# A change to a kernel

A Trainium2 kernel in Tile. Each change is traced through the code before it is run; then its result is given, and at the end why.

## The inputs

From the reference program:

~~~python
D_MODEL = 1024
BATCH = 1
SEQ = 1024
DEPTH = 1
CHUNK = 64
N_LEFT_CHUNKS = 8
HEAD_DIM = 64
N_HEADS_A = 8
N_HEADS_B = 8
WIDTH_A = N_HEADS_A * HEAD_DIM
WIDTH_B = N_HEADS_B * HEAD_DIM
MIX_WIDTH = WIDTH_A + WIDTH_B
MAX_REL = 128
Q_BLOCK = 128
D_FF = 2816
CONV_WIDTH = 3
EPS = 1e-6
NEG_INF = -1e30
kernel_name = "hybrid_chunked_stickbreaking_convffn"
_drawn_inputs = setup_inputs
def setup_inputs(seed: int = 0) -> dict:
    key = jax.random.key(seed)
    ks = jax.random.split(key, 16)
    f32 = jnp.float32
    x = jax.random.normal(ks[0], (BATCH, SEQ, D_MODEL), f32)
    norm1_g = 1.0 + 0.02 * jax.random.normal(ks[1], (DEPTH, D_MODEL), f32)
    w_in = jax.random.normal(ks[2], (DEPTH, D_MODEL, 3 * MIX_WIDTH), f32) * D_MODEL ** -0.5
    rel_bias = 0.1 * jax.random.normal(ks[3], (DEPTH, N_HEADS_A, 2 * MAX_REL + 1), f32)
    norm_a_g = 1.0 + 0.02 * jax.random.normal(ks[4], (DEPTH, WIDTH_A), f32)
    norm_b_g = 1.0 + 0.02 * jax.random.normal(ks[5], (DEPTH, WIDTH_B), f32)
    w_out = jax.random.normal(ks[6], (DEPTH, MIX_WIDTH, D_MODEL), f32) * MIX_WIDTH ** -0.5
    norm2_g = 1.0 + 0.02 * jax.random.normal(ks[7], (DEPTH, D_MODEL), f32)
    w_ffn_in = jax.random.normal(ks[8], (DEPTH, D_MODEL, 2 * D_FF), f32) * D_MODEL ** -0.5
    conv_w = jax.random.normal(ks[9], (DEPTH, CONV_WIDTH, 2 * D_FF), f32) * CONV_WIDTH ** -0.5
    conv_b = 0.01 * jax.random.normal(ks[10], (DEPTH, 2 * D_FF), f32)
    w_ffn_out = jax.random.normal(ks[11], (DEPTH, D_FF, D_MODEL), f32) * D_FF ** -0.5
    final_g = 1.0 + 0.02 * jax.random.normal(ks[12], (D_MODEL,), f32)
    return {"x": x, "norm1_g": norm1_g, "w_in": w_in, "rel_bias": rel_bias,
            "norm_a_g": norm_a_g, "norm_b_g": norm_b_g, "w_out": w_out,
            "norm2_g": norm2_g, "w_ffn_in": w_ffn_in, "conv_w": conv_w,
            "conv_b": conv_b, "w_ffn_out": w_ffn_out, "final_g": final_g}
def setup_inputs(seed=0):
    import zlib
    import numpy as np
    out = dict(_drawn_inputs(seed))
    spreads = {}
    factors = {'norm_a_g': 5.319, 'norm_b_g': 5.129, 'norm2_g': 5.023, 'conv_b': 8.0, 'final_g': 2.887}
    for name, (base, spread) in spreads.items():
        noise = np.random.default_rng([zlib.crc32(name.encode()), seed]).standard_normal(out[name].shape)
        drawn = base * np.exp(spread * noise) if base else spread * noise
        out[name] = __import__('jax').numpy.asarray(drawn.astype(out[name].dtype))
    for name, factor in factors.items():
        out[name] = (out[name] * factor).astype(out[name].dtype)
    return out
~~~

## The kernel

This version passes the check below. Parts that the changes do not touch are left out, as marked.

~~~python
from collections import deque
from contextlib import ExitStack, contextmanager
import concourse.bass as bass
import concourse.tile as tile
from concourse import mybir
from concourse._compat import with_exitstack
from concourse.masks import make_identity, make_lower_triangular
F32 = mybir.dt.float32
F32R = mybir.dt.float32r
BF16 = mybir.dt.bfloat16
AF = mybir.ActivationFunctionType
ALU = mybir.AluOpType
AX = mybir.AxisListType
P = 128
T = 1024
D = 1024
KT = 8
G = 2
GW = 512
# ... lines 20 to 24 left out
RING = 7
POOL_I = (0, 3, 6)
T_SLOTS = {
    "t2": ("s0", "s1", "s2", "s3"), "t3": ("s11", "s6", "h1", "l1"), "t4": ("h2", "l2", "x4", "x5"),
}
# ... lines 30 to 36 stand in the diff
BEHIND_V = {"V": 1.0, "S": 5.0, "D": 7.0}
RATE_B, LEAD_B = 10.0, 4.0
RATES_A, LEAD_A = (11.0, 13.0, 13.0, 13.0), 6.5
LAG = 0.25
# ... lines 41 to 46 left out
ROW_STEP = 7
PATIENCE = 12
WARM = 10
TAIL_A = (6, 8, 4)
# ... lines 51 to 57 stand in the diff
@with_exitstack
def tile_hybrid_block(
    ctx: ExitStack,
    tc: tile.TileContext,
    xT: bass.AP,
    x_rows: bass.AP,
    consts: bass.AP,
# ... lines 65 to 70 left out
    outT: bass.AP,
):
    nc = tc.nc
    V, S, PE, GP = nc.vector, nc.scalar, nc.tensor, nc.gpsimd
    cp = ctx.enter_context(tc.tile_pool(name="cp", bufs=1))
    wp = ctx.enter_context(tc.tile_pool(name="wp", bufs=2))
    ps = ctx.enter_context(tc.tile_pool(name="ps", bufs=2, space=bass.MemoryType.PSUM))
    dp = ctx.enter_context(tc.tile_pool(name="dp", bufs=1, space=bass.MemoryType.DRAM))
    pools = {}
    @contextmanager
    def stage(name):
        with tc.tile_pool(
            name=f"{name}p", bufs=2, space=bass.MemoryType.PSUM, reuse_waits="tile"
        ) as pools["psum"]:
            with tc.tile_pool(name=f"{name}s", bufs=2, reuse_waits="tile") as pools["sbuf"]:
                yield
    def big(name):
        return pools["psum"].tile([P, 2 * GW], F32, tag="big", name=name)
    def zbank(name):
        return pools["psum"].tile([P, GW], F32, tag="z", name=name, bufs=4)
    def med(name):
        return ps.tile([P, GW], F32, tag="med", name=name)
    def pj(name):
# ... lines 94 to 103 stand in the diff
    GP.memset(ones, 1.0)
    eps = one("eps", "eps", shape=(P, 1))
    GP.memset(eps, EPS)
    def sub(out, a, b, eng=None):
        (eng or V).tensor_tensor(out=out, in0=a, in1=r32(b), op=ALU.subtract)
# ... lines 109 to 113 left out
            raw = wp.tile([P, D], F32, tag="wr", name=f"{name}_r", bufs=1)
# ... lines 115 to 120 left out
    def rows(g):
        return slice(g * GW, (g + 1) * GW)
    def mm3(outs, wh, wl, sl, mh, ml, first, last, groups=(0, 1)):
        for i, (w, t) in enumerate(((wh, mh), (wh, ml), (wl, mh))):
            for o, g in zip(outs, groups):
                PE.matmul(
                    o, w[:, sl], t[:, rows(g)],
                    start=first and i == 0, stop=last and i == 2,
                )
    def cols(k):
        return slice(k * P, (k + 1) * P)
    def root(r, sums, width):
        S.activation(r, sums, AF.Sqrt, bias=eps, scale=1.0 / width)
        V.reciprocal(r, r)
    def totals(sums, nc_, name):
        o = med(f"{name}_ms")
        for n, s in enumerate(sums):
            for c in range(nc_):
                PE.matmul(
                    o[:, 2 * c : 2 * c + 2], s[:, cols(c)], ones,
                    start=n == 0 and c == 0, stop=n == len(sums) - 1, skip_group_check=True,
                )
        return o[:, : 2 * nc_].rearrange("p (c u) -> p c u", u=2)[:, :, 0]
    def rstd(sums, c0, c1, width, rn, name):
        root(rn[:, c0:c1], totals(sums, c1 - c0, name), width)
    def across(ob, rn, c0, c1):
        for c in range(c0, c1):
            PE.transpose(ob[:, cols(c - c0)], rn[:, c : c + 1].to_broadcast([P, P]), ident)
    def spread(rn, c0, c1, rb, name):
        ob = med(f"{name}_rb")[:, : (c1 - c0) * P]
        across(ob, rn, c0, c1)
        S.copy(rb, ob)
    def hpair(k, name, tags=None):
        th, tl = tags or (f"h{k}", f"l{k}")
        return one(th, f"{name}h{k}", F32R), one(tl, f"{name}l{k}", F32R)
    rn1 = one("rn1", "rn1", shape=(P, 8))
    rn2 = one("rn2", "rn2", shape=(P, 8))
    rn3 = one("rn3", "rn3", shape=(P, 8))
    with tc.tile_pool(name="kp", bufs=2) as kp:
        def work(tag, name, dt=F32):
            return pools["sbuf"].tile([P, 2 * GW], dt, tag=tag, name=name)
        def half_work(tag, name, dt=F32, bufs=4):
            return pools["sbuf"].tile([P, GW], dt, tag=tag, name=name, bufs=bufs)
        def slot(k, name, dt=F32):
            return one(f"x{k}", name, dt, pool=cp if k < 8 else kp) if k < 8 else kp.tile(
# ... lines 166 to 196 left out
        def all_v():
# ... lines 198 to 202 left out
            def own(tag, dt=F32R, shape=(P, T)):
                return pools["sbuf"].tile(list(shape), dt, tag=tag, name=f"v_{tag}", bufs=1)
# ... lines 205 to 216 left out
            t2_low = area(wp.tile([P, D], F32R, tag="wr", name="t2l", bufs=1)) + [
                kp.tile([P, GW], F32R, tag="eb", name=f"t2l{i}") for i in range(2)
            ]
            t4_low = []
            row = area(kp.tile([P, D], F32, tag="rb", name="row", bufs=1))
# ... lines 222 to 460 left out
        class Flow:
            def __init__(self):
                self.now, self.free, self.chains = 0.0, dict.fromkeys("VSGDL", 0.0), []
            def add(self, *ops, after=(), behind=None, slack=0.0):
                c = Chain(ops, self.now + LAG + slack, after, behind, slack)
                self.chains.append(c)
                return c
            def start(self, c):
                if c.behind and not c.behind.begun or not all(a.done for a in c.after):
                    return None
                ready = max([c.t] + [a.t for a in c.after])
# ... lines 472 to 501 left out
            def need(self, *chains):
                self.emit(*chains)
                self.now = max([self.now] + [c.t for c in chains])
# ... lines 505 to 507 left out
        def on_v(n, do, own="V"):
            return own, n / 960 + 0.075, 0.09, do
        def on_s(n, do):
            return "S", n / 1200 + 0.1, 0.1, do
# ... lines 512 to 593 left out
                        t = pools["sbuf"].tile([P, T], F32R, tag=tag, name=f"{what}_{self.n}", bufs=1)
# ... lines 595 to 597 left out
                        l = pools["sbuf"].tile([P, GW], F32R, tag="c", name=f"{what}l_{self.n}", bufs=1)
# ... lines 599 to 607 left out
        flow, raw_chains = Flow(), {}
# ... lines 609 to 661 left out
        A, B = slice(0, 64), slice(64, 128)
# ... lines 663 to 701 left out
        def project_qk(n):
            for what in ("q", "k") if n > 4 else ("k",):
# ... lines 704 to 709 left out
                for i, (g, k) in enumerate(steps):
# ... lines 711 to 722 left out
                    last = count[g] == KT
# ... lines 724 to 750 left out
        HS = (A, B)
        class BlockB:
# ... lines 753 to 792 left out
                    self.at[h] = pools["sbuf"].tile(
                        [P, T + P], F32, tag="pt", name=f"t{self.nm}_{h}"
                    )
# ... lines 796 to 805 left out
            def output(self, yy):
# ... lines 807 to 809 left out
                for j in range(nk):
                    for h in range(2):
                        off = (i + j) * P + h * 64
# ... lines 813 to 830 left out
        class BlockA:
# ... lines 832 to 836 left out
            def scores(self, h):
# ... lines 838 to 840 left out
                bias, qs, nm = bias_of[p][0], cols(i), f"a{p}_{i}_{h}"
                s, mine = bigs.get(f"s{nm}")
# ... lines 843 to 847 left out
                elif nk == 1:
# ... lines 849 to 854 left out
                for o, k0, kw in regions:
                    PE.matmul(o, q[:, qs], k[:, k0 : k0 + kw], start=True, stop=False)
                    PE.matmul(o, q[:, qs], l[:, k0 : k0 + kw], start=False, stop=True)
                    flow.work(kw / 1200 + 0.03)
                bb = bias[:, h, :] if nk > 1 else bias[:, h, :P]
                if not h:
                    self.st = kp.tile([P, 6], F32, tag="st", name=f"st{nm}", bufs=4)
                st = self.st
                pr = pools["sbuf"].tile([P, 5 * P], F32, tag="ws", name=f"p{nm}", bufs=3)
# ... lines 864 to 871 left out
                def top():
                    V.tensor_reduce(
                        out=st[:, h : h + 1], in_=full, axis=AX.XY if nk == 5 else AX.X, op=ALU.max,
# ... lines 875 to 877 left out
                self.chain[h] = flow.add(
                    on_v(2 * P + 100 * (nk == 5), mask),
                    on_v(w, top),
                    on_s(w + 170, lambda: S.activation(
                        po, full, AF.Exp, bias=st[:, h : h + 1], accum_out=st[:, 2 + h : 3 + h]
                    )),
                    after=[bias_of[p][1]],
                )
                if h:
                    self.scale = flow.add(
                        on_v(8, lambda: V.reciprocal(st[:, 4:6], st[:, 2:4])), after=self.chain
                    )
                mine.append(self.chain[h])
            def turn(self, h):
                nk, nm = self.nk, f"a{self.p}_{self.i}"
                m = min(nk, 4)
                ready(self.chain[h])
                odd = self.i % 2
                if not h and not odd:
                    pts[self.p] = pools["sbuf"].tile([P, 2, 10, P], F32, tag="pt", name=f"pt{nm}", bufs=1)
                pt = self.pt = pts[self.p]
# ... lines 899 to 904 stand in the diff
                        PE.transpose(tp[:, cols(b)], self.pr[src][:, cols(c)], ident)
                    flow.work(0.109 * len(parts))
                    w = len(parts)
                    tp = tp[:, : w * P].rearrange("p (b c) -> p b c", c=P)
# ... lines 909 to 920 stand in the diff
                ready(*self.turned, *mate.turned)
                parts = [(i + u, pt[:, :, 2 * u : 2 * u + 2, :], slice(0, 2 * P)) for u in range(1, min(mate.nk, 4) + 1)]
                parts.append((i, pt[:, :, 0, :], slice(0, P)))
                if mate.nk == 5:
                    parts.append((i + 5, pt[:, :, 1, :], slice(P, 2 * P)))
                for j, (c, t, q) in enumerate(parts):
                    for h in range(2):
                        PE.matmul(
                            yy[HS[h], q], v[:, c * P + h * 64 : c * P + (h + 1) * 64], t[:, h],
                            start=j == 0, stop=j == len(parts) - 1, skip_group_check=True,
# ... lines 931 to 937 stand in the diff
            for c in range(4):
                PE.matmul(
                    o[:, 2 * c : 2 * c + 2], sums[:, cols(c)], ones,
                    start=c == 0, stop=True, skip_group_check=True,
                )
            flow.work(0.9)
            o = o[:, :8].rearrange("p (c u) -> p c u", u=2)[:, :, 0]
            if extra:
                op = on_v(4, lambda: V.tensor_tensor(out=out, in0=out, in1=o, op=ALU.add))
            else:
                op = on_v(4, lambda: V.tensor_copy(out, o))
            mine.append(flow.add(op, after=extra))
            return mine[0]
        def flow_root(r, after):
            return flow.add(
                on_s(1300, lambda: S.activation(r, r, AF.Sqrt, bias=eps, scale=1.0 / 512)),
# ... lines 954 to 956 left out
        def flow_spread(rn, g, rb, name):
            ob, mine = meds.get(f"{name}_rb")
            across(ob, rn, 4 * g, 4 * g + 4)
            flow.work(0.44)
            mine.append(flow.add(on_s(GW, lambda: S.copy(rb, ob))))
            return mine[0]
        def prepare_b(g):
            r = rows(g)
            for i in range(4, 8):
                if g == 0:
                    yh[i], yl[i] = hpair(i, "y")
                def begin(i=i):
                    for t, x in zip(spill[i - 4], (yh[i], yl[i])):
                        nc.sync.dma_start(r32(x[:, r]), t[:, r])
                yb_chains[i, g] = flow.add(load(512, begin), after=[spilled[i - 4]])
        def out_part(wh, wl, base, d, g, name):
            o, mine = pjs.get(f"{name}_{d}_{g}")
            for k in range(base, base + 4):
# ... lines 975 to 979 left out
                if c:
                    flow.need(c)
                off = (k - base) * 256 + (d % 2) * P
                mm3([o], wh, wl, slice(off, off + P), yh[k], yl[k], k == base, k == base + 3, (g,))
# ... lines 984 to 986 left out
            x = x2[d][:, rows(g)]
            rb, rb_chains = rb_of[base]
            scaled = flow.add(
                on_v(GW, lambda: V.tensor_tensor(out=o, in0=o, in1=rb[:, rows(g)], op=ALU.mult)),
# ... lines 991 to 998 left out
        def load_x2(d):
            x2[d] = one(X2_TAGS[d], f"x2_{d}")
            x2_chains[d] = flow.add(load(512, lambda: nc.sync.dma_start(x2[d], xT[d])))
# ... lines 1002 to 1012 left out
        rb1 = kp.tile([P, T], F32, tag="rb", name="rb1", bufs=1)
        at = {"qk": -1, "av": -1}
        zs, bs = Banks(zbank, flow.need, 4), Banks(med, flow.need)
        eb_last = [None, None]
        def product(o, own, left, what, start=True):
# ... lines 1018 to 1028 left out
        def out_in_place(n, what, t, r, after):
            x = {}
            def scale():
# ... lines 1032 to 1046 left out
        def copy_chain(do, after=()):
# ... lines 1048 to 1050 left out
        def early(n):
            own = ahead[n]
# ... lines 1053 to 1115 left out
        def first_query():
            own = ahead[0]
# ... lines 1118 to 1123 left out
            for g in range(G):
                o, mine = zs.get(f"q4_{g}")
                for k in range(KT):
                    mm3([o], lead["h"], lead["l"], cols(k), hh[k], hl[k], k == 0, k == KT - 1, (g,))
                    flow.work(0.68)
                    if (g, k) == (0, 3):
                        for i in range(2):
                            ob, his = zs.get(f"rb1_ob{i}")
# ... lines 1132 to 1163 left out
        def ready(*chains):
            for c in chains:
                while not c.done or c.t > flow.now + 0.3:
                    us = next(fill, None)
                    if us is None:
                        break
                    done[0] += us
            flow.need(*chains)
        def need(n):
            advance()
            while n not in qk_chains:
                c = next(fill)
                if c is not None:
                    done[0] += c
                advance()
            if n not in v_of:
                raise RuntimeError("v was not asked for")
# ... lines 1181 to 1187 left out
        def finish_b(n, y):
            gain, parts = c1(C_GY + 4 + n), []
# ... lines 1190 to 1207 left out
            ops = [on_s(GW, lambda r=r: S.activation(y[:, r], y[:, r], AF.Square)) for r in halves]
            if n:
                ops.append(on_g(T, lambda: GP.tensor_tensor(out=yb_of[0], in0=yb_of[0], in1=y, op=ALU.add)))
            spilled[n] = flow.add(*ops, after=sum(parts, []) + spilled[n - 1 : n], slack=SLACK)
        with stage("b"):
            b_acts = [pools["sbuf"].tile([P, T], F32, tag=f"b{i}", name=f"acts{i}", bufs=1) for i in range(3)]
            first = pools["sbuf"].tile([P, T], BF16, tag="first", name="first", bufs=1)
            GP.memset(first, 0.0)
# ... lines 1216 to 1222 left out
            for b in range(len(items) + 3):
                cur, h = items[b] if b < len(items) else (None, 0)
                step = (RATE_B / 16 if cur else DRAIN) / (1.5 if b < 2 else 3)
                if cur:
                    n = cur.n
                    if n not in yb_of:
                        need(n)
                        ready(*qk_chains[n])
                        yb_of[n] = kp.tile([P, T], F32, tag=f"y{(0, 1, 2, 1)[n]}", name=f"y{n}", bufs=1)
                        at["qk"] = n - 1
                    cur.scores(h)
# ... lines 1234 to 1238 left out
                if ending:
                    pair, ending = ending, []
                    n = pair[0].n
                    if pair[0].i == ORDER_B[0]:
                        ready(*v_chains[n])
                    yy, mine = meds.get(f"y{pair[0].nm}")
                    i0, i1 = sorted(o.i for o in pair)
                    for o in pair:
                        o.output(yy[:, cols(o.i == i1)])
                    def copy(y=yb_of[n], yy=yy, i0=i0, i1=i1):
                        S.copy(
                            y.rearrange("p (c t) -> p c t", t=P)[:, i0 : i1 + 1 : i1 - i0, :],
                            yy[:, : 2 * P].rearrange("p (c t) -> p c t", t=P),
                        )
                    mine.append(flow.add(on_s(2 * P, copy)))
                    y_chains.setdefault(n, []).append(mine[0])
                    if pair[-1].i == ORDER_B[-1]:
# ... lines 1256 to 1258 left out
                        finish_b(n, yb_of[n])
# ... lines 1260 to 1266 left out
            flow.drain()
        a_stage = stage("a")
        a_stage.__enter__()
        blocks = [BlockA(p, i) for p in range(4) for i in range(KT)]
# ... lines 1271 to 1279 stand in the diff
            def copy():
                if i % 4 == 1:
                    yq_of[p] = kp.tile([P, GW], F32, tag="sq", name=f"yq{p}_{i}", bufs=1)
                V.tensor_tensor(
                    out=yq_of[p][:, (i % 4 - 1) * P : (i % 4 + 1) * P], in0=yy[:, : 2 * P],
                    in1=x["t"][:, : 2 * P], op=ALU.mult,
                )
# ... lines 1287 to 1290 left out
            c = fs.chain(on_s(2 * P, spread), on_v(2 * P, copy), then=yq_chains, slack=0.0)[1]
            mine.append(c)
            yq_chains[0] = c
            if i % 4 == 1:
                return
            if i == 3:
                yh[p] = kp.tile([P, T], F32R, tag=f"y{p}", name=f"yh{p}", bufs=1)
                if p < 2:
                    yl[p] = work("wq", f"yl{p}", F32R)
                else:
                    yl[p] = kp.tile([P, T], F32R, tag="v", name=f"yl{p}", bufs=4)
                if p == 0:
                    sq_of[0] = kp.tile([P, T], F32, tag="y3", name="sq_a", bufs=1)
            gain, yhr, ylr, sq = c1(C_GY + p), yh[p][:, r], yl[p][:, r], sq_of[0][:, r]
            def low():
                V.scalar_tensor_tensor(
                    out=ylr, in0=yq_of[p], scalar=gain, in1=r32(yhr), op0=ALU.mult, op1=ALU.subtract
                )
            ops = [
                on_s(GW, lambda: S.activation(yhr, yq_of[p], AF.Copy, scale=gain)),
# ... lines 1311 to 1317 stand in the diff
        for b in range(len(blocks) + 2):
            cur = blocks[b] if b < len(blocks) else None
            turning = blocks[b - 1] if 0 <= b - 1 < len(blocks) else None
            ending = blocks[b - 2] if 0 <= b - 2 < len(blocks) else None
            step = (cur.cost * RATES_A[cur.p] if cur else DRAIN) / 4
            if b == len(blocks):
                at["qk"] = 7
            if cur and cur.i == 0:
                n, p = cur.n, cur.p
                at["qk"] = n - 1
                need(n)
                ready(*qk_chains[n])
            advance()
            if cur and cur.i == 4 and cur.p < 3:
                need(cur.n + 1)
            if b in (2, 3):
                g = b - 2
                rn_chains["b", g] = flow_totals(yb_of[0][:, rows(g)], f"nb_{g}", rn2[:, 4 * g : 4 * g + 4])
                if g == 1:
                    rn_chains["b"] = flow_root(rn2, [rn_chains["b", g] for g in range(G)])
            if cur and cur.p == 0 and cur.i in (3, 6):
                load_v(cur.i // 3 + 5)
            if cur and cur.i == 2:
                if cur.p < 3:
                    load_bias(cur.p + 1)
                if cur.p == 1:
                    flow.need(rn_chains["b"])
                    rbb = kp.tile([P, T], F32, tag="v", name="rbb", bufs=4)
# ... lines 1346 to 1355 stand in the diff
                if ending and h == 0 and ending.i % 2:
                    if ending.i == 1:
                        ready(*v_chains[ending.n])
# ... lines 1359 to 1361 left out
                    for j in range(2):
                        blocks[b - 3 + j].spread(yy[:, cols(2 + j)])
# ... lines 1364 to 1371 left out
        for _ in range(TAIL_A[0]):
# ... lines 1373 to 1376 left out
        for _ in w_missed:
# ... lines 1378 to 1381 left out
        done_a = flow_root(rn3, [rn_chains["a", g] for g in range(G)])
        rba = kp.tile([P, T], F32, tag="rb", name="rba", bufs=1)
        for _ in range(TAIL_A[1]):
            next(fill, None)
        flow.need(done_a)
        rba_chains = []
        rb_of[0] = rba, rba_chains
        for g in range(G):
            for _ in range(TAIL_A[2]):
                next(fill, None)
            rba_chains.append(flow_spread(rn3, g, rba[:, rows(g)], f"na_{g}"))
        for _ in fill:
# ... lines 1394 to 1397 left out
        def norm_part(d, r, accs, pool, name):
            x2_part(x2, d, r, accs, pool, name)
        def x2_part(x2, d, r, accs, pool, name, sq=None):
            own = KT - len(accs)
            if d == 0 or d > own:
                S.activation(accs[max(d - own, 0)], x2[d][:, r], AF.Square)
            else:
                if sq is None:
                    sq = pool.tile([P, GW], F32, tag="sq", name=f"{name}_sq{d}", bufs=1)
                sq = sq[:, : r.stop - r.start]
                S.activation(sq, x2[d][:, r], AF.Square)
# ... lines 1409 to 1415 stand in the diff
            rstd(accs[g], 4 * g, 4 * g + 4, D, rn1, f"n2_{g}")
            yield
            ob = med(f"n2_{g}_rb")
            across(ob, rn1, 4 * g, 4 * g + 4)
            low = []
            for i, k in enumerate(K_ORDER[g]):
                if g == 0:
                    hp2[k] = hpair(k, "h2", H2_TAGS.get(k))
                f, (h, l) = x2[k][:, r], (t[:, r] for t in hp2[k])
                V.scalar_tensor_tensor(
                    out=f, in0=f, scalar=c1(C_G2 + k), in1=ob, op0=ALU.mult, op1=ALU.mult
# ... lines 1427 to 1431 left out
                if i == KT - 1:
# ... lines 1433 to 1438 left out
            S.copy(up_w[ct][0], up_r[ct])
        def first_low(ct):
            sub(up_w[ct][1], up_r[ct], up_w[ct][0])
# ... lines 1442 to 1448 stand in the diff
                    for ct in (0, NF):
                        nc.sync.dma_start(up_r[ct], w_up[ct])
                if g == 0 and d % 2 == 0:
# ... lines 1452 to 1459 left out
                if first is not None:
                    first_high(first)
                nc.sync.dma_start(x2_d[d][:, rows(g)], x2[d][:, rows(g)])
# ... lines 1463 to 1473 stand in the diff
        def minus(out, a, b, eng):
            eng.tensor_tensor(out=out, in0=a, in1=b, op=ALU.subtract)
        def plus(out, a, b, eng):
            eng.tensor_tensor(out=out, in0=a, in1=b, op=ALU.add)
        def piece(src, name, eng=None):
            h, l = [fp.tile([P, GW], F32R, tag=t, name=f"{name}{t}", bufs=RING) for t in ("ph", "pl")]
# ... lines 1480 to 1489 left out
        class Left:
# ... lines 1491 to 1505 left out
            def make(self, what, eng=None):
# ... lines 1507 to 1509 left out
                elif what == "s2":
                    minus(g[:, lo], v[:, lo], g[:, lo], eng or V)
                elif what == "s4":
# ... lines 1513 to 1515 left out
            def high(self, what):
                h, l = [
                    fp.tile([P, GW], F32R, tag=t, name=f"u{what}_{self.f}{t}", bufs=RING)
# ... lines 1519 to 1527 left out
        def combine(what, k):
            a, b, t1 = x2[k], x2[k + 4], raw_t1(k)
# ... lines 1530 to 1537 left out
        def combine_all(what):
            low = None
            for k in range(4 if what == "t4" else 0):
                minus(x2[k + 4][:, lo], x2[k + 4][:, lo], x2[k + 4][:, hi], V)
# ... lines 1542 to 1557 left out
        def product(o, f, left, what, start=True):
            wh, wl = up_p[f].pop(left)
            for k in range(4):
                bh, bl = right(what, k)
                for i, (w, t) in enumerate(((wh, bh), (wh, bl), (wl, bh))):
                    PE.matmul(
                        o, w[:, cols(k)], t, start=start and k == 0 and i == 0,
                        stop=k == 3 and i == 2, skip_group_check=True,
                    )
        class Finish:
# ... lines 1568 to 1571 left out
            def first(self, w):
# ... lines 1573 to 1575 left out
                S.activation(t, self.c[w], AF.Identity, bias=c1(C_CB + ct), scale=c1(C_W2 + ct))
            def taps(self, w):
                ct, o, t = self.ct(w), self.c[w], self.t[w]
                for lag, c in ((1, C_W1), (2, C_W0)):
                    V.scalar_tensor_tensor(
                        out=t[:, : T - lag], in0=o[:, lag:], scalar=c1(c + ct),
                        in1=t[:, : T - lag], op0=ALU.mult, op1=ALU.add,
# ... lines 1583 to 1585 left out
            def gate(self):
                V.tensor_tensor(out=self.t["v"], in0=self.t["v"], in1=self.t["g"], op=ALU.mult)
                nc.sync.dma_start(act_d[self.f], self.t["v"])
        def up_first():
            o = {(g, ct): zbank(f"u{ct}_{g}") for g in range(G) for ct in (0, NF)}
            c = {f: (at("s7", f"cg{f}"), at("s8", f"cv{f}")) for f in (0,)}
# ... lines 1592 to 1597 stand in the diff
                w1[n] += [piece(raws[n][:, r], f"up1_{n}{i}") for i, r in enumerate(halves)]
            def plain(o, w, k, g, first, last, r=None):
                wh, wl = w
                for i, (a, t) in enumerate(((wh, 0), (wh, 1), (wl, 0))):
                    PE.matmul(
                        o, a[:, cols(k if r is None else r)], hp2[k][t][:, rows(g)],
                        start=first and i == 0, stop=last and i == 2,
                    )
# ... lines 1606 to 1612 stand in the diff
                        next(norms[1])
                    plain(o[0, ct], up_w[ct], k, 0, k == 0, k == KT - 1)
                    n += 1
                S.copy(c[0][ct // NF][:, lo], o[0, ct])
# ... lines 1617 to 1622 left out
            for i, k in enumerate(K_ORDER[1]):
                for ct in (0, NF):
                    plain(o[1, ct], up_w[ct], k, 1, i == 0, i == KT - 1)
# ... lines 1626 to 1641 left out
            def product_1(n, bank):
                os = [bank(f"u1_{n}{g}") for g in range(G)]
                for k in range(KT):
                    for g in range(G):
                        plain(os[g], w1[n][k // 4], k, g, k == 0, k == KT - 1, k % 4)
                return lambda: [S.copy(c[1][n][:, rows(g)], os[g]) for g in range(G)]
# ... lines 1648 to 1800 left out
        def prepare_down(entry):
# ... lines 1802 to 1804 left out
            a, b, nm = None, None, f"{p}_{i}"
# ... lines 1806 to 1853 left out
        ready = iter([(i, p) for _, i, p in entries])
        steps = {}
        def step_down():
            e = next(ready, None)
# ... lines 1858 to 1868 left out
        waiting = []
        def freed(i, p):
# ... lines 1871 to 1877 left out
            elif i == 5 and p in (5, 6):
# ... lines 1879 to 1890 left out
        def last_down(chunk, x2):
            accs = [
                at(where[1 + i // 2, 2 + i % 2], f"n3_acc{i}") for i in range(4)
            ]
            res = [
                at(where[7, i], f"res{i}").rearrange("p (d t) -> p d t", d=4) for i in range(2)
            ]
            sqs = [at(where[8, i], f"n3_sq{i}") for i in range(2)]
            def final(c0, c_end):
# ... lines 1900 to 1925 stand in the diff
                        todo.pop(0)
            todo = []
            for c0, c_end in LAST:
                sl = slice(c0 * P, c_end * P)
                for d in range(KT):
                    o = (med if d % 2 else pj)(f"dnl_{d}_{c0}")[:, : (c_end - c0) * P]
                    for n, f in enumerate(chunk):
                        (wh, wl), (xh, xl) = last_w[f], last_x[f]
                        for i, (w, t) in enumerate(((wh, xh), (wh, xl), (wl, xh))):
                            PE.matmul(
# ... lines 1936 to 1945 stand in the diff
                    elif d in (2, 3, 4):
                        go(1)
                todo.append(final(c0, c_end))
# ... lines 1949 to 1959 stand in the diff
                load_up(f + 2)
            left = Left(f + 1) if f + 1 < NF else None
            if left:
                def after(n):
                    pass
            else:
                for n, slot in enumerate(("wr", "h0", "s4", "s5")):
                    load_down(0, n, slot)
                def after(n):
# ... lines 1969 to 1976 left out
                    if n == 3:
                        for p, slot in zip(range(1, 5), ("x6", "x7", "x0", "x1")):
                            load_down(p, 2, slot)
                        for p, slot in zip(range(1, 5), ("x2", "x3", "h3", "l3")):
# ... lines 1981 to 1985 left out
        for d, slot in enumerate(("h4", "l4", "h5", "l5", "h6", "l6", "h7", "l7")):
# ... lines 1987 to 1989 left out
        for n, (c, i, p) in enumerate(entries):
            ps_ = CHUNKS[c]
            if p == ps_[0]:
                if i == 2:
                    bank[c, i] = bank[c, 0]
                elif i in (3, 6):
# ... lines 1996 to 2008 left out
            for m in range(4):
                for j, (w, t) in enumerate(((wh, xh), (wh, xl), (wl, xh))):
                    PE.matmul(
                        o[m], w[:, cols(m)], t,
                        start=i in (0, 1, 4, 5) and p == ps_[0] and j == 0,
                        stop=p == ps_[-1] and j == 2, skip_group_check=True,
# ... lines 2015 to 2030 left out
        with tc.manual_schedule(engines={V.engine, GP.engine}):
            last_down([2 * NP, 2 * NP + 1], x2n)
    pe_order.__exit__(None, None, None)
def _layout(inputs):
    import numpy as np
    def a(name):
        return np.asarray(inputs[name])
    def cols(v):
        return v.reshape(-1, P).T
    def tiles(w):
        k, n = w.shape
        return w.reshape(k // P, P, n // P, P).transpose(2, 1, 0, 3).reshape(n // P, P, k)
    w_in = a("w_in")[0]
    w_v = np.concatenate([w_in[:, 2560:3072], w_in[:, 1024:1536]], axis=1)
    w_out = a("w_out")[0].reshape(2, 4, P, 4, 2 * P)[::-1].transpose(0, 3, 2, 1, 4).reshape(8, P, D)
    w_v = w_v.reshape(8, P, D)
    rel = a("rel_bias")[0]
    idx = np.clip(np.arange(2 * P)[None, :] - np.arange(P)[:, None], -P, P) + P
    conv_w = a("conv_w")[0]
# ... lines 2050 to 2057 stand in the diff
    )
    return {
        "xT": a("x")[0, ::-1].T.reshape(KT, P, T),
        "x_rows": a("x")[0, ::-1].reshape(KT, P, D),
        "consts": consts,
        "toep": rel[:, idx].transpose(1, 0, 2),
# ... lines 2064 to 2069 left out
def kernel(**inputs):
# ... lines 2071 to 2075 left out
    for name, v in _layout(inputs).items():
        v = _np.ascontiguousarray(v)
        arrays[f"in_{name}_dram"] = v
        args.append(
            nc.dram_tensor(f"in_{name}_dram", v.shape, mybir.dt.from_np(v.dtype), kind="ExternalInput").ap()
        )
    out = nc.dram_tensor("out_0_dram", (KT, P, T), F32, kind="ExternalOutput").ap()
# ... lines 2083 to 2086 left out
~~~

## The check

Each version is built for the chip and then run in the instruction-level simulator with its race detector on. The run must end, and the outputs must be finite and agree with the reference within bounds. A version can fail by a data race, a semaphore race, a deadlock, NaN or inf, wrong values, a read of memory that it has not written, or a refusal by the build. The simulator fills memory that was never written with NaN and refuses most reads of bytes that still belong to an earlier tile. Tile gives a tile its slot at its first write; tiles of one tag take their slots in the order in which the code first writes them, while other ready work may be reordered; a deadlock over slots is found when the kernel is built. The race detector takes semaphore waits and drains, with what follows from them, as order. Queue order serves between TensorE's matmuls and transposes, except in the row-tile case below; on another engine it does not order a compute instruction's write after an earlier compute instruction's read, whatever the distance. It also counts as data races, when nothing orders them, two engines on one PSUM bank and 32-partition quadrant, reads included; two matmuls from different row tiles of one tiling mode into one bank and quadrant; and two Pool instructions in which different Q7 cores both read or both write the same 16 partitions, the cores being counted from each operand's start partition. A wait on an engine's compute instruction covers its earlier compute instructions. Most reads of SBUF or PSUM bytes last written under another tensor's name are refused, padding included.

## Change 1, to the kernel above

~~~diff
--- before.py
+++ after.py
@@ -30,7 +30,8 @@
 CHUNKS = (range(5), range(5, 10))
 LAST = ((0, 3), (3, 6), (6, 8))
 ORDER_B = (7, 0, 6, 1, 5, 2, 4, 3)
-POOL_D = {3: (2,), 6: (6, 7), 8: (2, 4)}
+POOL_D = {3: (2,), 6: (6, 7)}
+ENDS = ((0, 0), (4, 0), (2, 1), (6, 0))
 BACK, BACK_STEP = 1.0, 0.6
 BEHIND_V = {"V": 1.0, "S": 5.0, "D": 7.0}
 BACK, BACK_STEP = 1.0, 0.6
@@ -51,7 +52,7 @@
 X2_TAGS = ("h1", "l1", "h2", "l2", "x4", "x5", "h0", "l0")
 LATE_W = ("wo6", "wo7")
 H2_TAGS = {0: ("x6", "x7"), 1: ("x0", "x1"), 2: ("x2", "x3")}
-C_G1, C_G2, C_GY, C_GF, C_W0, C_W1, C_W2, C_CB, C_TB = 0, 8, 16, 24, 32, 76, 120, 164, 208
+C_G1, C_G2, C_GY, C_GF, C_TB, C_W0, C_W1, C_W2, C_CB = 0, 8, 16, 24, 32, 40, 84, 128, 172
 C_N = 216
 def r32(ap):
     return ap.bitcast(F32)
@@ -94,10 +95,12 @@
         return ps.tile([P, GW], F32, tag="pj", name=name)
     def one(tag, name, dt=F32, shape=(P, T), pool=cp):
         return pool.tile(list(shape), dt, tag=tag, name=name)
-    cst = one("cst", "cst", shape=(P, C_N))
-    nc.scalar.dma_start(cst, consts[:, :C_N])
+    cst = one("cst", "cst", shape=(P, C_W0))
+    nc.scalar.dma_start(cst, consts[:, :C_W0])
+    conv = {}
     def c1(off):
-        return cst[:, off : off + 1]
+        t, off = (cst, off) if off < C_W0 else (conv["t"], off - C_W0)
+        return t[:, off : off + 1]
     ident = one("ident", "ident", shape=(P, P))
     make_identity(nc, ident)
     ones = one("ones", "ones", shape=(P, 2))
@@ -899,6 +902,13 @@
                 turns = [(f"{h}", pt[:, h, 3 * odd : 3 * odd + 2 * m - 1 : 2, :], [(h, b) for b in range(m)])]
                 if h and nk == 5:
                     turns.append(("2", pt[:, :, 1 if odd else 8, :], [(b, 4) for b in range(2)]))
+                if h:
+                    if not odd:
+                        shares[self.p] = pools["sbuf"].tile([P, 2, 2, 64], F32, tag="sh", name=f"sh{nm}", bufs=1)
+                    o, share = shares[self.p][:, odd], self.st[:, 4:6].rearrange("p (h c) -> p h c", c=1)
+                    self.share = o, flow.add(
+                        on_s(P, lambda o=o: S.copy(o, share.to_broadcast([P, 2, 64]))), after=[self.scale]
+                    )
                 for name, o, parts in turns:
                     tp, mine = meds.get(f"tp{nm}_{name}")
                     for b, (src, c) in enumerate(parts):
@@ -909,12 +919,9 @@
                     mine.append(flow.add(on_s(w * P, lambda o=o, tp=tp: S.copy(o, tp))))
                     self.turned += mine
             def spread(self, rr):
-                flow.need(self.scale)
-                for h in range(2):
-                    PE.matmul(
-                        rr[HS[h], :], self.st[:, 4 + h : 5 + h].to_broadcast([P, 64]), ident,
-                        start=True, stop=True, skip_group_check=True,
-                    )
+                o, wide = self.share
+                flow.need(wide)
+                PE.transpose(rr, o.rearrange("p h c -> p (h c)"), ident)
                 flow.work(0.11)
             def output(self, yy, mate):
                 i, v, pt = self.i, v_of[self.n], self.pt
@@ -931,7 +938,7 @@
                         )
                     flow.work(0.109 * (q.stop - q.start) / P)
                 flow.work(0.15)
-        pts, x2, yh, yl, yb_of, yq_of, bias_of = {}, {}, {}, {}, {}, {}, {}
+        shares, pts, x2, yh, yl, yb_of, yq_of, bias_of = {}, {}, {}, {}, {}, {}, {}, {}
         rb_of, sq_of, y_chains, x2_chains, yb_chains = {}, {}, {}, {}, {}
         def flow_totals(sums, name, out, extra=()):
             o, mine = meds.get(f"{name}_ms")
@@ -1271,9 +1278,10 @@
         run(LEAD_A)
         last_sum, rn_chains, yq_chains = {}, {}, [None]
         def add_last(g):
-            flow.need(yq_chains[0])
+            own = yq_of[3] if g else sq_of[0][:, rows(0)]
+            flow.need(last_sum[3, g])
             rn_chains["a", g] = flow_totals(
-                yq_of[3], f"na{g}", rn3[:, 4 * g : 4 * g + 4], [rn_chains["a", g]]
+                own, f"na{g}", rn3[:, 4 * g : 4 * g + 4], [rn_chains["a", 1]] if g else ()
             )
         def collect(p, i, yy, mine):
             r, ops = rows(i // 4), []
@@ -1311,7 +1319,7 @@
                 on_v(GW, low, "VL"),
                 on_s(GW, lambda: S.activation(yq_of[p] if p else sq, yq_of[p], AF.Square)),
             ]
-            if 0 < p < 3:
+            if 0 < p < 3 or p and not r.start:
                 ops.append(on_g(GW, lambda: GP.tensor_tensor(out=sq, in0=sq, in1=yq_of[p], op=ALU.add)))
             yq_chains[0] = flow.add(*ops, after=[c])
             last_sum[p, i // 4] = yq_chains[0]
@@ -1346,10 +1354,9 @@
                     rb_of[4] = rbb, [
                         flow_spread(rn2, g, rbb[:, rows(g)], f"nb_{g}") for g in range(G)
                     ]
-            if cur and cur.p == 3 and cur.i in (3, 4):
-                g = cur.i - 3
-                ready(last_sum[2, g])
-                rn_chains["a", g] = flow_totals(sq_of[0][:, rows(g)], f"na_{g}", rn3[:, 4 * g : 4 * g + 4])
+            if cur and cur.p == 3 and cur.i == 4:
+                ready(last_sum[2, 1])
+                rn_chains["a", 1] = flow_totals(sq_of[0][:, rows(1)], "na_1", rn3[:, 4:8])
             for h in range(2):
                 if cur:
                     cur.scores(h)
@@ -1409,7 +1416,7 @@
                 GP.tensor_tensor(out=accs[0], in0=accs[0], in1=sq, op=ALU.add)
         wa = []
         acc0 = kp.tile([P, 2 * GW], F32, tag="v", name="n2_acc0", bufs=4)
-        accs = {0: [acc0[:, rows(i)] for i in range(2)]}
+        accs = {0: [acc0[:, rows(0)]]}
         hp2 = [None] * KT
         def second_norm(g):
             r = rows(g)
@@ -1442,7 +1449,7 @@
         for g in range(G):
             if g == 1:
                 at1 = wp.tile([P, 2 * GW], F32, tag="wr", name="n2_at1", bufs=1)
-                accs[1] = [at1[:, rows(i)] for i in range(2)]
+                accs[1] = [at1[:, rows(0)]]
             for d in range(KT):
                 if (g, d) == (0, 5):
                     up_r = {ct: kp.tile([P, D], F32, tag="v", name=f"up{ct}_r", bufs=4) for ct in (0, NF)}
@@ -1463,11 +1470,12 @@
                 norm_part(d, rows(g), accs[g], kp, f"n2_{g}")
                 if first is not None:
                     first_low(first)
-                for _ in range((0, (1, 1, 1, 1, 1, 1, 1, 2)[d])[g]):
+                for _ in range((0, (0, 1, 1, 1, 1, 1, 2, 2)[d])[g]):
                     next(norms[0])
         a_stage.__exit__(None, None, None)
     with stage("ffn"):
         fp = pools["sbuf"]
+        conv["t"] = fp.tile([P, C_N - C_W0], F32, tag="conv", name="conv", bufs=1)
         def at(slot, name, dt=F32):
             pool = wp if slot == "wr" else fp if slot[0] == "s" else cp
             return pool.tile([P, T], dt, tag=slot, name=name, bufs=1)
@@ -1592,6 +1600,7 @@
             raws = [at(t, f"up1_r{i}") for i, t in enumerate(("s9", "s10"))]
             for t, ct in zip(raws, (1, NF + 1)):
                 nc.sync.dma_start(t, w_up[ct])
+            nc.sync.dma_start(conv["t"], consts[:, C_W0:C_N])
             load_up(2)
             w1 = [[], []]
             def weights1(n):
@@ -1606,7 +1615,7 @@
             n = 0
             for ct in (0, NF):
                 for k in range(KT):
-                    if n == 5:
+                    if n == 6:
                         next(norms[1])
                         weights1(0)
                     if n >= 10:
@@ -1900,26 +1909,37 @@
                 sl = slice(c0 * P, c_end * P)
                 last = accs[: {3: 1, 6: 2, 8: 4}[c_end]]
                 rstd([a[:, sl] for a in last], c0, c_end, D, rn2, f"n3_{c0}")
+                if c_end == KT:
+                    for d in range(4, KT):
+                        gain(d)
                 yield
                 n = (c_end - c0) * P
                 ob = zbank(f"n3_{c0}_rb")[:, :n]
                 across(ob, rn2, c0, c_end)
                 rb = fp.tile([P, GW], F32, tag="eb", name=f"n3_{c0}_rbs", bufs=1)[:, :n]
                 S.copy(rb, ob)
+                if c_end == KT:
+                    for a, g in ENDS:
+                        y = res[a // 4][:, a % 4 : a % 4 + 2, :]
+                        f = (rb if g else ob).rearrange("p (o t) -> p o t", o=1).to_broadcast([P, 2, n])
+                        (GP if g else V).tensor_tensor(out=y, in0=y, in1=f, op=ALU.mult)
+                        nc.sync.dma_start(outT[a : a + 2, :, sl].rearrange("d p t -> p d t"), y)
+                    return
                 pool_d = POOL_D[c_end]
                 for d in range(KT) if c_end == 6 else sorted(range(KT), key=lambda d: d not in pool_d):
-                    x = x2[d][:, sl]
-                    y = res[d // 4][:, d % 4, :] if c_end == KT else x
+                    x = y = x2[d][:, sl]
                     if d in pool_d:
                         GP.tensor_tensor(out=y, in0=x, in1=rb, op=ALU.mult)
                     else:
                         V.scalar_tensor_tensor(
                             out=y, in0=x, scalar=c1(C_GF + d), in1=ob, op0=ALU.mult, op1=ALU.mult
                         )
-                    if c_end < KT:
-                        nc.sync.dma_start(outT[d][:, sl], y)
+                    nc.sync.dma_start(outT[d][:, sl], y)
                     if d not in pool_d:
                         yield
+            def gain(d):
+                y = res[d // 4][:, d % 4, :]
+                S.activation(y, y, AF.Copy, scale=c1(C_GF + d))
             def go(steps):
                 for _ in range(steps):
                     while todo and next(todo[0], 1):
@@ -1936,10 +1956,14 @@
                                 o, w[:, cols(d)], t[:, sl], start=n == 0 and i == 0,
                                 stop=n == len(chunk) - 1 and i == 2,
                             )
-                    V.tensor_tensor(out=x2[d][:, sl], in0=x2[d][:, sl], in1=o, op=ALU.add)
+                    y = x2[d][:, sl] if c_end < KT else res[d // 4][:, d % 4, :]
+                    V.tensor_tensor(out=y, in0=x2[d][:, sl], in1=o, op=ALU.add)
                     last = accs[: {3: 1, 6: 2, 8: 4}[c_end]]
-                    x2_part(x2, d, sl, [a[:, sl] for a in last], None, f"n3_{c0}", sqs[d % 2][:, :GW])
-                    if d in POOL_D[c_end]:
+                    x2_part({d: y}, d, slice(0, y.shape[1]), [a[:, sl] for a in last], None, f"n3_{c0}", sqs[d % 2][:, :GW])
+                    if c_end == KT:
+                        if d < 4:
+                            gain(d)
+                    elif d in POOL_D[c_end]:
                         S.activation(x2[d][:, sl], x2[d][:, sl], AF.Copy, scale=c1(C_GF + d))
                     if c_end < KT:
                         go((d > 1) + 2 * (d == KT - 1))
@@ -1949,11 +1973,6 @@
             go(3)
             next(todo[-1])
             go(20)
-            for i in range(4):
-                nc.sync.dma_start(
-                    outT[2 * i : 2 * i + 2, :, sl].rearrange("d p t -> p d t"),
-                    res[i // 2][:, 2 * (i % 2) : 2 * (i % 2) + 2, :],
-                )
         done = up_second(up_first())
         for f in range(3, NF):
             if f + 2 < NF:
@@ -2050,8 +2069,8 @@
     consts = np.concatenate(
         [
             cols(a("norm1_g")[0]), cols(a("norm2_g")[0]), cols(a("norm_a_g")[0]),
-            cols(a("norm_b_g")[0]), cols(a("final_g")), cols(conv_w[0]), cols(conv_w[1]),
-            cols(conv_w[2]), cols(a("conv_b")[0]), np.broadcast_to(rel[:, -1], (P, 8)),
+            cols(a("norm_b_g")[0]), cols(a("final_g")), np.broadcast_to(rel[:, -1], (P, 8)),
+            cols(conv_w[0]), cols(conv_w[1]), cols(conv_w[2]), cols(a("conv_b")[0]),
             np.zeros((P, GW), np.float32),
         ],
         axis=1,
~~~

### Trace

1. Inventory of the hunks.
 - `POOL_D` loses entry 8 and `ENDS` is added.
 - The constants are reordered; `cst` shrinks to 40 columns, and a 176-column `conv` tile appears in the ffn stage.
 - `turn`/`spread`: new tag `sh` (bufs=1, [P,2,2,64]), an S copy, and one transpose instead of two matmuls. `shares` dict.
 - `add_last`: group 0 totals come from `sq_of[0]`, group 1 from `yq_of[3]` plus `rn_chains["a", 1]`. `collect`: the GP add into `sq` also runs for p=3 on rows(0). The early totals remain for g=1 only.
 - Second norm: one accumulator per group, new `next(norms[0])` counts, and `n == 6` in `up_first`.
 - `last_down`: the last column chunk goes straight into `res`, with gains on S, `ENDS` products and DMAs.
 - `_layout`: order of the columns.

2. Constants. 8+8+4+4+8 = 32, so `C_TB` = 32. Adding 8 gives `C_W0` = 40. Each conv row has 5632/128 = 44 columns: 84, 128, 172, end 216 = `C_N`. `_layout` concatenates in that order. `c1(C_W0 + ct)` maps to column `ct` of `conv["t"]`, which has 176 columns. The DMA `nc.sync.dma_start(conv["t"], consts[:, C_W0:C_N])` is written in `up_first`; the printed reads of conv constants stand in `Finish`, whose users come after, in `up_second(up_first())`. Other offsets used (`C_G2`, `C_GY`, `C_GF`) are below 40. This closes.

3. `sh` tile. For block i even, `turn(1)` makes a new tile; block i+1 writes `[:, 1]`. `spread` for the pair runs when `ending.i` is odd, at h == 0 of iteration b. The next even block is `turning` in that same iteration and adds its S copy only in `turn(1)`. Does the new tile's first write precede the old tile's last read in code? The h == 0 branch comes first, so no. The lambda binds `o=o` before the loop `for name, o, parts in turns` rebinds `o`; `share` is assigned once per call. `self.scale` is set in `scores(1)`, one iteration earlier. Closed by the `if ending and h == 0` line.

4. Values of the spread. `o` is [P, 2, 64] contiguous, flattened to [P, 128]; its transpose gives row h*64+c = share of head h over tokens. The old matmuls with `ident` gave the same 64 rows per head. The transpose is fp32 on SBUF operands into PSUM with full 128 partitions. It starts its own columns and leaves no open group behind, as each old matmul with `start=True, stop=True` did. Space: +1024 bytes for `sh`, -704 for `cst`, a net +320; the total cannot be formed.

5. `collect` for p=3. The condition `0 < p < 3 or p and not r.start` parses as `(0 < p < 3) or (p and not r.start)`. For i=3, `r` = rows(0), start 0, so the GP add runs for p=3; for i=7 the start is 512, so it does not. The arithmetic is right: group 0 then holds all four squares, and `add_last(0)` copies totals without an extra term. Group 1 keeps the three-plus-one split.

6. Lifetimes for that add. Who owns the bytes of `sq`? At p=0: `sq_of[0] = kp.tile([P, T], F32, tag="y3", name="sq_a", bufs=1)`. At i == 3 of every p: `yh[p] = kp.tile([P, T], F32R, tag=f"y{p}", name=f"yh{p}", bufs=1)`. With p=3 the tag is `"y3"`, in the same pool `kp`, with one slot. So `yh[3]` takes the slot of `sq_a`.
 Trips: p=0 uses y0 and makes `sq_a` in y3. p=1 uses y1, p=2 uses y2, no clash with y3. p=3 clashes.

7. How did the old code survive? Block (3,3) is `ending` when `cur` is (3,5). The old totals of `sq_of[0]` for g=0 and g=1 were taken at `cur.i` 3 and 4, before `collect(3, 3, ...)`. The old add was skipped at p=3. So `sq_a` had no access after `yh[3]`'s first write.

8. New code at `collect(3, 3, ...)`. `ops` in order:
 - a: `S.activation(yhr, yq_of[p], AF.Copy, scale=gain)`, the first write of `yh3`, needs slot y3.
 - b: `low` on V, reads `yhr` and `yq_of[3]`.
 - c: `S.activation(yq_of[p] ..., yq_of[p], AF.Square)`, overwrites `yq_of[3]` in place.
 - d: `GP.tensor_tensor(out=sq, in0=sq, in1=yq_of[p], op=ALU.add)`, reads and writes `sq_a`.
 Then `add_last(0)` lets TensorE read `sq_of[0][:, rows(0)]`.
 The slot of `sq_a` is released only after all its accessors, d and those matmuls included. So a waits for d. d reads what c writes, so d waits for c. c overwrites what a reads, so c waits for a. That is a closed cycle a → d → c → a.

9. Could something break the cycle? A second slot would, but both tiles state `bufs=1`. A reassignment of `sq_of[0]` before p=3 would, but the printed `collect` body is contiguous from `if i == 3:` to the ops and assigns it only at `if p == 0`. Some lines around the `collect` call are left out; none printed rebinds it, and `add_last` itself still reads `sq_of[0]`. Reordering does not help, since a, c and d are tied by data. Even apart from c, the totals of `sq_a` follow d. The suspicion stands. g=1 is clean of its own accord: its totals of `sq_a` are issued at `cur.i == 4`, before `collect(3, 3)`.

10. Second norm. With one accumulator, `own` = 7, so d=0 writes `accs[0]`, and d=1..7 add into it; none is lost. The `next` counts were 7·1+2 = 9 and are now 0+5·1+2+2 = 9. At each d the new cumulative count is at or below the old, so in-place writes come no earlier. `n == 6` still precedes the `n >= 10` calls.

11. `last_down`. `res` views are [P, 4, 256], and chunk (6, 8) is 256 wide, so `y` matches `o`. Square reads `y` before `gain(d)` rescales it for d < 4; for d = 4..7 the gain is after `rstd`. `ENDS` covers 0-1, 4-5, 2-3, 6-7 once each. GP gets `rb` in SBUF, V gets `ob` from PSUM as its only PSUM input, and the Trainium skill (PSUM page) forbids GpSimd there and a second PSUM tensor input on VectorE. Generator steps: final(0,3) has 8 yields, used up by 5+3 calls in chunk 2; final(3,6) gets 3 then 3 of its 7, and `go(20)` finishes it and the last one. `res` is now written during the last chunk's matmuls; whether `last_w` or `last_x` sits in the same slots is in left-out lines.

12. Weighing. The one certain fault is slot y3: the first write of `yh3` waits for the release of `sq_a`, which needs an add that follows that very write through `yq_of[3]`. It holds on every schedule and is found while slots are handed out at build. Everything else traced closes or cannot be judged. The forecast is a deadlock over the `"y3"` slot.

Verdict before the run: it deadlocks (chance of passing: 5 in 100).

### Result

The version deadlocked.

~~~text
DeadlockException: Deadlock detected!
Tile wo4_r_5338 (needed by I-5339, InstDMACopy from kernel.py::629) is waiting for a slot of tag 'wr' of pool 'wp' (bufs=1); all of that tag's slots are held by wo6_r_5049.
Tile yh3_5137 (needed by I-5164, InstActivation from kernel.py::1318) is waiting for a slot of tag 'y3' of pool 'kp' (bufs=1); all of that tag's slots are held by sq_a_3766.
Tile sa3_6_1_5184 (needed by I-5185, InstMatmult from kernel.py::859) is waiting for a slot of tag 'big' of pool 'ap' (bufs=2); all of that tag's slots are held by sa3_5_1_5146, sa3_6_0_5172.
If the tiles on a line above must be live at the same time, raise bufs= for their tag or give some of them another tag.
  line 2102, in kernel: with tile.TileContext(nc, schedule_with_timeline_sim=True) as tc:
~~~

## Trying a fix

Steps 6 to 9 found this fault: yh3_5137 (I-5164, line 1318) waits for slot y3 of kp, held by sq_a_3766. The wr and big lines are likely its consequences. The new p = 3 sum needs another slot before `yh3`; tag "rb" is likely free between `rb1` and `rba`.

~~~diff
--- before.py
+++ after.py
@@ -1358,4 +1358,9 @@
                 ready(last_sum[2, 1])
                 rn_chains["a", 1] = flow_totals(sq_of[0][:, rows(1)], "na_1", rn3[:, 4:8])
+                three, sq_of[0] = sq_of[0], kp.tile([P, T], F32, tag="rb", name="sq_l", bufs=1)
+                flow.need(flow.add(
+                    on_s(GW, lambda o=sq_of[0][:, rows(0)], t=three[:, rows(0)]: S.copy(o, t)),
+                    after=[last_sum[2, 0]],
+                ))
             for h in range(2):
                 if cur:
~~~

The copy and the group 1 totals are the last readers of `sq_a`, both issued before `collect(3, 3)`; the p = 3 add and its totals then use `sq_l`, so `yh3` waits for nothing that follows it. No space is added. The risk is a left-out late reader of `rb1` or another user of "rb", or a second fault in `last_down`, whose `res` slots are left out. Passing is somewhat likelier than not. Chance of passing: 64 in 100.

The patched version passed the check.

The run confirms that `sq_l` frees slot y3 for `yh3`, curing the fault for the check; the patched version was not run on a chip. The guess that "rb" is free between `rb1` and `rba` held; other users in left-out lines remain unseen. The change's group 0 sum is kept, at the price of one more 512-column copy on S, and a `flow.need` before block 4 of p=3. The slot wait of `rba` for `sq_l` adds no new order, since `rba` is spread from `rn3`, whose group 0 part comes from the totals of `sq_l`. The patch changes no `wr` or `big` tile, so its pass bears out that those two waits followed from the fault at y3.

## Why change 1 failed

A slot passes on only when all accesses of its old tile are over, so none of them may depend on the new tile's first write or on work ordered behind it. The rule comes from the stated slot behaviour and the build's message. Before the change, the test `0 < p < 3` and the early totals of both groups ended the use of `sq_a` before the last `collect` steps claimed its slot.

On a chip. The build stops while the instructions are being ordered, so no program exists and nothing reaches a chip.

The trace in hindsight. The forecast was right. Step 8 decided it, with step 6 finding the shared slot. The recounts hold: 1024 - 704 = 320 bytes, 9 norm steps before and after, 8 yields in `final(0,3)` and 7 in `final(3,6)`. Step 9 allowed for left-out lines around the `collect` call, and step 8 placed the `add_last(0)` read although its call is not printed; the build's message, with slot y3 held by `sq_a_3766`, settles the first, and the slot cycle does not need the second. Step 11 left open whether `res` shares slots with `last_w` or `last_x`. The patched version keeps those edits, as well as the `sh` tile, the constants and the norm changes, so its pass settles these doubts for the check.

To carry over. When a change adds a later use of a tile, look for the tile of the same tag that takes over its slot (with `bufs=1`, the next one), and check whether the use depends on that tile's first write or on work ordered behind it.
